# A change to a kernel

A Trainium2 kernel in Tile. Each change is traced through the code before it is run; then its result is given, and at the end why.

## The inputs

From the reference program:

~~~python
D_MODEL = 1024
BATCH = 1
SEQ = 1024
DEPTH = 2
GRID_W = 64
CTX_LEN = 256
EPS = 1e-6
NEG_INF = -1e30
MIX_WIDTH = D_MODEL
A_GROUPS = 4
A_CHUNK = 128
A_WIDTH = MIX_WIDTH // 2
A_GDIM = A_WIDTH // A_GROUPS
B_HEADS = 8
B_WIDTH = MIX_WIDTH - A_WIDTH
B_HDIM = B_WIDTH // B_HEADS
NA_ROWS = 8
NA_COLS = 16
NA_QCB = NA_COLS
NA_KCB = 2 * NA_COLS
C_HEADS = 16
C_KV_HEADS = 4
C_HDIM = D_MODEL // C_HEADS
C_QBLOCK = 128
ROPE_THETA = 10000.0
D_FF = 2816
CONV_W = 3
N_EVEN = (DEPTH + 1) // 2
N_ODD = DEPTH // 2
IN_AB = 2 * A_WIDTH + 3 * B_WIDTH
IN_C = (C_HEADS + 2 * C_KV_HEADS) * C_HDIM
kernel_name = "hybrid_gmlp_natten_gqa_convffn_dit"
_drawn_inputs = setup_inputs
def setup_inputs(seed: int = 0) -> dict:
    key = jax.random.key(seed)
    ks = jax.random.split(key, 24)
    nrm = lambda k, shape, s: jax.random.normal(k, shape, jnp.float32) * s
    return {
        "x": nrm(ks[0], (BATCH, SEQ, D_MODEL), 1.0),
        "c": nrm(ks[1], (BATCH, D_MODEL), 1.0),
        "ctx": nrm(ks[2], (BATCH, CTX_LEN, D_MODEL), 1.0),
        "c_ctx": nrm(ks[3], (D_MODEL,), 1.0),
        "w_ada": nrm(ks[4], (DEPTH, D_MODEL, 6 * D_MODEL), 0.5 * D_MODEL ** -0.5),
        "b_ada": nrm(ks[5], (DEPTH, 6 * D_MODEL), 0.02),
        "norm_g": 1.0 + nrm(ks[6], (DEPTH, 4, D_MODEL), 0.05),
        "w_in_ab": nrm(ks[7], (N_EVEN, D_MODEL, IN_AB), D_MODEL ** -0.5),
        "a_w_s": nrm(ks[8], (N_EVEN, A_GROUPS, A_CHUNK, A_CHUNK), A_CHUNK ** -0.5),
        "a_b_s": 1.0 + nrm(ks[9], (N_EVEN, A_GROUPS, A_CHUNK), 0.1),
        "a_v_g": 1.0 + nrm(ks[10], (N_EVEN, A_WIDTH), 0.05),
        "b_rpb": nrm(ks[11], (N_EVEN, B_HEADS, 2 * NA_ROWS - 1, 2 * NA_COLS - 1), 0.5),
        "w_out_ab": nrm(ks[12], (N_EVEN, MIX_WIDTH, D_MODEL), MIX_WIDTH ** -0.5),
        "w_qkv_c": nrm(ks[13], (N_ODD, D_MODEL, IN_C), D_MODEL ** -0.5),
        "c_q_g": 1.0 + nrm(ks[14], (N_ODD, C_HDIM), 0.05),
        "c_k_g": 1.0 + nrm(ks[15], (N_ODD, C_HDIM), 0.05),
        "w_out_c": nrm(ks[16], (N_ODD, C_HEADS * C_HDIM, D_MODEL), (C_HEADS * C_HDIM) ** -0.5),
        "w_up": nrm(ks[17], (DEPTH, D_MODEL, 2 * D_FF), D_MODEL ** -0.5),
        "conv_w": nrm(ks[18], (DEPTH, CONV_W, 2 * D_FF), CONV_W ** -0.5),
        "conv_b": nrm(ks[19], (DEPTH, 2 * D_FF), 0.02),
        "w_down": nrm(ks[20], (DEPTH, D_FF, D_MODEL), D_FF ** -0.5),
    }
def setup_inputs(seed=0):
    import zlib
    import numpy as np
    out = dict(_drawn_inputs(seed))
    spreads = {}
    factors = {'a_b_s': 2.91, 'a_v_g': 5.235, 'b_rpb': 5.819, 'c_q_g': 8.0, 'c_k_g': 8.0, 'conv_b': 5.538}
    for name, (base, spread) in spreads.items():
        noise = np.random.default_rng([zlib.crc32(name.encode()), seed]).standard_normal(out[name].shape)
        drawn = base * np.exp(spread * noise) if base else spread * noise
        out[name] = __import__('jax').numpy.asarray(drawn.astype(out[name].dtype))
    for name, factor in factors.items():
        out[name] = (out[name] * factor).astype(out[name].dtype)
    return out
~~~

## The kernel

This version passes the check below. Parts that the changes do not touch are left out, as marked.

~~~python
import math
from contextlib import ExitStack, contextmanager
import numpy as np
import concourse.bass as bass
import concourse.tile as tile
from concourse import bass_utils, mybir
F32 = mybir.dt.float32
F32R = mybir.dt.float32r
AF = mybir.ActivationFunctionType
ALU = mybir.AluOpType
AX = mybir.AxisListType
PSUM = bass.MemoryType.PSUM
DRAM = bass.MemoryType.DRAM
P = 128
T = 1024
C = 256
S = T + C
NT = S // P
D = 1024
KD = D // P
# ... lines 21 to 23 left out
NH = DFF // P
HF = 512
# ... lines 26 to 40 left out
class Net:
# ... lines 42 to 48 left out
        self.sp = pool("sp", 4)
        self.dr = pool("dr", 1, space=DRAM)
    def t(self, pool, shape, tag, bufs=None, dt=F32):
        self.n += 1
        kw = {} if bufs is None else {"bufs": bufs}
        return pool.tile(list(shape), dt, tag=tag, name=f"{tag}_{self.n}", **kw)
    def bank(self):
        return self.t(self.b1, [P, 512], "b1")
# ... lines 57 to 67 left out
    def in_order(self, *engines):
        traced = self.nc.cur_bb.bb.instructions
        last = traced[-1]
        yield
        start = next(k for k in reversed(range(len(traced))) if traced[k] is last) + 1
        kinds, before = [e.engine for e in engines], {}
# ... lines 74 to 87 left out
    def split(self, hi, lo, src, hi_eng="s", lo_eng="v"):
        nc = self.nc
        if hi_eng == "s":
            nc.scalar.copy(hi, src)
        else:
            nc.vector.tensor_copy(hi, src)
        if lo_eng == "p":
            nc.gpsimd.tensor_tensor(lo, src, hi.bitcast(F32), op=ALU.subtract)
        else:
            nc.vector.tensor_tensor(lo, src, hi.bitcast(F32), op=ALU.subtract)
    def wload(self, src, shape):
        raw = self.t(self.wp, [P, 1024], "wraw", 3)
# ... lines 100 to 124 left out
        self.ident = c([P, P], "ident")
# ... lines 126 to 130 left out
        self.ones = c([P, 64], "ones")
# ... lines 132 to 153 left out
    def ada_units(self, pool, l, b, bufs, small, acc, turn):
        nc = self.nc
        raw = None
        for k in range(KD + 1):
# ... lines 158 to 162 left out
            if k < KD:
                raw = self.t(pool(), [P, 2048], "awr", bufs)
# ... lines 165 to 170 left out
        pt = turn()
# ... lines 172 to 182 left out
    def steps(self, g, n):
        for _ in range(n):
            next(g, None)
# ... lines 186 to 194 left out
    def gate_row(self, l, which, rows, small):
        nc = self.nc
        q0, off = 2 * which, (3 * which + 2) * D
        raw = self.t(self.dr, [2, D], f"gr{l}{which}")
# ... lines 199 to 233 left out
    def norm_apply(self, batch, xm, mod, ks=range(KD)):
        nc = self.nc
        A, B = mod
# ... lines 237 to 248 left out
    def norm_in(self, segs, xm, mod):
        for batch in self.norm_load(segs):
            self.norm_apply(batch, xm, mod)
# ... lines 252 to 276 left out
    def squares(self, src, ss):
        junk = self.t(self.bj, [P, HF], "bj") if self.junk is None else self.junk
# ... lines 279 to 295 left out
    def unit_rows(self, h, eng="s"):
        ss = self.t(self.sp, [P, 2], "ss2", 8)
# ... lines 298 to 300 left out
        if eng == "s":
# ... lines 302 to 304 left out
    def turned(self, hs, mod, s, put, then=None):
        A, B = mod
        for j0 in range(0, KD, 2):
            ps = self.t(self.bt, [P, 512], "b1")
            for j in (j0, j0 + 1):
                o = ps[:, (j - j0) * 256:(j - j0 + 1) * 256]
                for i, h in enumerate(hs):
                    self.nc.tensor.transpose(o[:, i * P:(i + 1) * P], h[:, j * P:(j + 1) * P], self.ident)
# ... lines 313 to 318 left out
    def split_in_place(self, hi, lo, eng="v"):
        nc = self.nc
        nc.vector.tensor_copy(hi, lo.bitcast(F32))
        (nc.gpsimd if eng == "p" else nc.vector).tensor_tensor(lo, lo.bitcast(F32), hi.bitcast(F32), op=ALU.subtract)
    def xm_turned(self, hs, mod, s, hi, lo):
        self.turned(hs, mod, s, lambda j: self.tmp(), lambda j, x: self.split(hi(j), lo(j), x, "v", "p" if self.junk is not None and j % 2 else "v"))
    def tmp(self):
        if self.junk is not None:
            return self.t(self.pp, [P, 256], "tq", 4)
        self.ntmp = (self.ntmp + 1) % 2
        if self.ntmp:
            self.tm = self.t(self.bm, [P, HF], "bm")
            return self.tm[:, :256]
        return self.tm[:, 256:]
# ... lines 333 to 339 stand in the diff
            self.split(xm[0][k][:, :n], xm[1][k][:, :n], raw[:, :n], "v", eng)
    def out_proj(self, ops, w, groups, gates, src, dst):
        nc = self.nc
        hf = 0
        for tiles in groups:
            ys = {}
            for last in range(2):
                ws = self.wcols(w, hf * HF, HF, KD)
                for t in tiles:
                    ps = self.t(self.by, [P, HF], "by")
                    self.gemm_tok(ps, ops(t), ws)
                    if not last:
                        y, ss = self.t(self.pp, [P, HF], "y", self.yb), self.t(self.sp, [P, 2], "ss2", 8)
                        nc.scalar.copy(y, ps)
# ... lines 354 to 359 left out
    def up_weights(self, l, j, ctx, pool, again=False):
# ... lines 361 to 367 left out
        def part(src):
            hi, lo = self.t(self.wp, [P, 1024], "whi", 4, F32R), self.t(self.wp, [P, 1024], "wlo", 4, F32R)
            n = src.shape[1]
            self.split(hi[:, :n], lo[:, :n], src)
            return [tuple(y[:, c:c + HF].rearrange("p (k n) -> p k n", k=4) for y in (hi, lo)) for c in range(0, n, HF)]
        def sums(i):
            A11, A12, A21, A22 = (r[:, c:c + HF] for r in (load(j), load(NH + j)) for c in (0, HF))
            if i == 1:
                box["s"] = self.t(pool(), [P, 1024], "sw", 1)
            s0, s1 = box["s"][:, :HF], box["s"][:, HF:]
            if i == 1:
                nc.gpsimd.tensor_tensor(s0, A21, A22, op=ALU.add)
                nc.gpsimd.tensor_tensor(s1, s0, A11, op=ALU.subtract)
            else:
                nc.gpsimd.tensor_tensor(s0, A11, A21, op=ALU.subtract)
                nc.gpsimd.tensor_tensor(s1, A12, s1, op=ALU.subtract)
            return part(box["s"])
        def first():
            r = part(load(j))
            if again:
                box.clear()
            return r
        return [first, lambda: sums(1), lambda: sums(2), lambda: part(load(NH + j) if ctx else load(NH + j)[:, HF:])]
    def ffn_up(self, l, ctx, pre, zb, pool, side=None):
        nc = self.nc
        V, G = nc.vector, nc.gpsimd
        add = lambda o, x, y, e=V: e.tensor_tensor(o, x, y, op=ALU.add)
# ... lines 395 to 397 left out
        steps = [self.up_weights(l, j, ctx, pool, 2 <= j < pre) for j in range(NH)]
        ready, state = {}, {}
        X, Xc = {}, []
        def ahead(n):
            while order and len(ready) < n:
                j, i = order.pop(0)
                ready[j, i] = steps[j][i]()
# ... lines 405 to 407 left out
        def product(W, v):
            hi, lo = X[v]
            o = self.t(self.by, [P, HF], "by")
# ... lines 411 to 415 left out
        def plain(Ws):
            o = self.t(self.by, [P, HF], "by")[:, :C]
# ... lines 418 to 431 left out
        def one(j):
# ... lines 433 to 435 left out
            nc.scalar.copy(za[:, HF:], p1)
# ... lines 437 to 451 left out
        def two(j, hook=None):
            za, oa, og, a, d = state.pop(j)
            C11, C12 = za[:, :HF], za[:, HF:]
            S1, S2 = take(j, 1)
            p6 = product(S2, "T2")
            add(C12, p6, C12)
            p5 = product(S1, "T1")
            if hook:
                hook()
            zg = zt()
            C21, C22 = zg[:, :HF], zg[:, HF:]
            nc.scalar.copy(C22, p5)
            S3, S4 = take(j, 2)
            p7 = product(S3, "T3")
            add(C21, p7, C12)
            add(C12, C12, C22, G)
            add(C22, C21, C22, G)
            p3 = product(S4, "B22")
            add(C12, p3, C12)
            if oa is None:
                oa = ot()
                if ctx:
                    conv(oa[:, T:], plain(a), j)
            conv(oa[:, :T], za, j)
            d = d or take(j, 3)
            p4 = product(d[0] if not ctx else d[1], "T4")
            V.tensor_tensor(C21, C21, p4, op=ALU.subtract)
            if og is None:
                og = ot()
                if ctx:
                    conv(og[:, T:], plain(d), NH + j)
            conv(og[:, :T], zg, NH + j)
            nc.scalar.activation(og, og, AF.Silu)
            self.last_gate = V.tensor_tensor(oa, oa, og, op=ALU.mult)
            (nc.scalar if j == NH - 1 and not ctx else nc.sync).dma_start(self.hidD[j], oa[:, :T])
            if ctx:
                c = max(i for i, x in enumerate(self.CUT[:-1]) if x <= j % (NH // 2))
                nc.sync.dma_start(self.hidC[c][j // (NH // 2)][:, :, j % (NH // 2) - self.CUT[c], :], oa[:, T:].rearrange("p (x n) -> p x n", x=2))
        def run(X_, Xc_, hook1, hook2):
# ... lines 491 to 494 left out
            for j in range(NH):
                if j >= pre:
                    one(j)
                if side:
                    self.steps(side, 1 if j % 4 else 2)
                if j == NH - 1:
                    hook1()
                two(j, hook2 if j == NH - 1 else None)
# ... lines 503 to 505 left out
    FORM = {1: ("a11", "b11", None), 2: ("a12", "b21", None), 5: ("a21", "t1", ("a21", "a22", 1)),
            6: ("a21", "t2", ("a21", "a11", 0)), 3: ("a12", "b22", ("a12", "a21", 0)),
            7: ("a11", "t3", ("a22", "a21", 0)), 4: ("a22", "t4", None)}
    def down_sums(self, l, pool):
        nc, w = self.nc, self.a["w_down"][l]
        self.tD[l] = [self.t(self.dr, [P, 2, D], f"tD{l}_{k}") for k in range(NH // 2)]
        sub = lambda o, x, y: nc.gpsimd.tensor_tensor(o, x, y, op=ALU.subtract)
        for k in range(NH // 2):
# ... lines 514 to 520 stand in the diff
            sub(v, v, y)
            yield
# ... lines 523 to 529 stand in the diff
        V, G = nc.vector, nc.gpsimd
        w = self.a["w_down"][l]
        pairs = [(t, t + 4) for t in range(4)] + ([(8, 9)] if ctx else [])
        chunks = [range(x, y) for x, y in zip(self.CUT, self.CUT[1:])]
        res = {}
        cnt = [0, 0, 0]
        def load_b(c, nm):
            f = int(nm[1]) - 1
            res[nm] = []
            for k in chunks[c]:
                x = A()
                if nm[0] == "t":
                    src = self.tD[l][k][:, f % 2, (1 - f // 2) * HF:(2 - f // 2) * HF]
# ... lines 543 to 550 left out
        def load_a(c, nm):
            r, h = int(nm[1]) - 1, int(nm[2]) - 1
            res[nm] = []
            for i, k in enumerate(chunks[c]):
                x = blocks(nm, i)
                nc.sync.dma_start(x, self.hidD[k + h * (NH // 2)][:, r * HF:(r + 1) * HF])
                res[nm].append(x)
            if ctx:
                n = len(chunks[c])
                x = blocks(nm, 4)[:, :n * P]
                nc.sync.dma_start(x.rearrange("p (k n) -> p k n", k=n), self.hidC[c][h][:, r])
                res[nm].append(x)
        def prep(c, nm):
# ... lines 564 to 571 left out
            def weight(i):
                x = self.t(self.wp, [P, 1024], "wlo" if cnt[0] % 2 else "whi", 4, F32R)
                cnt[0] += 1
                self.split(x[:, :HF], x[:, HF:], res[b][i])
                o[1][i] = x[:, :HF], x[:, HF:]
            def hidden(i):
                hi, lo = (x[:, :res[a][i].shape[1]] for x in units(cnt[1]))
                cnt[1] += 1
                self.split(hi, lo, res[a][i])
# ... lines 581 to 583 left out
            sums = [lambda i=i: summed(a, asum, i, G) for i in range(nu)]
            both = lambda f, g: lambda: (f(), g())
            early = [both(f, g) for f, g in zip(early + [lambda: None], sums)]
# ... lines 587 to 591 left out
            m = units.n - units.used
            units.used = nu
            return early + late[:m], late[m:]
        def multiply(o, c, nm, p, k0, k1):
            xs, ws = ops[c, nm]
            n = len(ws)
            for k in range(k0, k1):
# ... lines 599 to 603 left out
        def first():
            for n in range(4):
                weights(n)
        def second():
            load_a(0, "a11")
            for f in sum(prep(*items[0]), []):
                f()
        def run(src, dst, sink):
# ... lines 612 to 614 left out
            def result(r):
                for p in range(len(pairs)):
                    x = rows[r, p] = self.t(self.pp, [P, D], f"y{r}_{p}", 1)
                    for f in range(2):
                        Y[f"{r + 1}{f + 1}", p] = x[:, f * HF:(f + 1) * HF]
# ... lines 620 to 636 left out
            def collect(c, nm, p, o):
                y11, y12, y21, y22 = (Y[q, p] for q in ("11", "12", "21", "22"))
                last = c == len(chunks) - 1
# ... lines 640 to 702 left out
            for n, (c, nm) in enumerate(items):
                weights(n + 4)
                early, late = prep(*items[n + 1]) if n + 1 < len(items) else ([], [])
                last = c == len(chunks) - 1
                np_ = len(pairs)
# ... lines 708 to 739 left out
    def mlp(self, xa, opA, l, ctx, yT, w_out, src, mid, dst, ahead=None, after=None):
# ... lines 741 to 746 left out
        with ExitStack() as e0:
            pool = lambda name, e: e.enter_context(tc.tile_pool(name=f"{name}{l}", reuse_waits="tile", bufs=1))
            xb = pool("xb", e0)
            B = lambda i: self.t(xb, [P, HF], f"xb{i}", 1, F32R)
            with self.banks(out=4, turn=2):
              with self.banks(junk=1, tmp=1):
                with ExitStack() as e1:
                  xb2 = pool("xd", e1)
                  E = lambda dt=F32: self.t(xb2, [P, HF], "xd", 16, dt)
                  with ExitStack() as e2:
# ... lines 757 to 780 left out
                      if l == 0:
                          side = self.ada_queue(lambda: up[0], [(1, b) for b in range(3)], bufs=1, small=lambda tag, p, n: self.t(up[0], [p, n], tag, 1),
                                                acc=lambda: self.t(self.bj, [P, HF], "bj"), turn=lambda: self.t(self.bt, [P, 512], "b1"))
# ... lines 784 to 825 left out
                  blocks = lambda nm, i: self.t(*((xb, [P, HF], f"xb{at[nm] + i}") if nm in at else (self.pp, [P, HF], f"{nm}_{i}")), 1)
                  units = Units(lambda i: B(where[i]), len(where) // 2)
# ... lines 828 to 846 left out
    def even_start(self, segs):
        nc, a, tc = self.nc, self.a, self.tc
        self.tD = {}
        self.es_ts = ExitStack()
        ts = self.es_ts.enter_context(tc.tile_pool(name="ts", reuse_waits="tile", bufs=1, side="right"))
        self.ts = self.down_sums(0, lambda: ts)
# ... lines 853 to 861 left out
        blocks = ((0,1),(1,1),(2,2),(4,2),(6,1),(7,1))
        with tc.tile_pool(name="aw0", reuse_waits="tile", bufs=1) as ap:
            def load(b):
                k0, n = blocks[b]
                res = []
                for h in range(2):
                    raw = self.t(ap, [P, 2048], "awr", 8)[:, :n * 1024].rearrange("p (k n) -> p k n", k=KD)
# ... lines 869 to 871 left out
            def wload(q):
                raw = self.t(self.wp, [P, 1024], "wraw", 3)
                self.w_ld = nc.sync.dma_start(v(raw), a["w_in_ab"][0, q * 256:q * 256 + 256, 0:512].rearrange("(k p) n -> p k n", p=P))
                return raw
            def sums(raws):
                ps = self.t(self.bx, [P, 512], "bx")
                w = raws[0].shape[2]
                for h, raw in enumerate(raws):
                    for k in range(KD):
                        g = k % 4
                        nc.tensor.matmul(ps[32 * g:32 * g + 32, h * w:h * w + w], self.cs[:, k, :], raw[:, k, :],
                                         start=(k < 4), stop=(k >= 4), tile_position=(0, 32 * g))
                rows = self.t(ap, [P, 512], "adar", 2)
                nc.vector.tensor_copy(rows[:, :2 * w], ps[:, :2 * w])
                return rows
            def columns(b, rows):
                k0, n = blocks[b]
                pt = self.bank()
# ... lines 890 to 898 left out
            def multiply(b, os):
                k0, n = blocks[b]
# ... lines 901 to 907 left out
            acc = [self.t(self.b2, [P, 2, 512], "b2") for _ in range(2)]
# ... lines 909 to 934 left out
    def even_in(self, mod, ready, seg1):
# ... lines 936 to 942 left out
        with tc.tile_pool(name="in0", reuse_waits="tile", bufs=1) as ip:
            xms = [self.xm0, self.xm_tiles(ip, 644)]
            ada = self.ada_queue(lambda: ip, [(0, 1), (0, 2)], bufs=2, small=lambda tag, p, n: self.t(self.tp, [P, 650], "t", 6)[:p, :n],
                                 acc=lambda: self.t(self.bx, [P, 512], "bx"), turn=self.bank)
            def part(wts, kind, ns, c):
# ... lines 948 to 986 left out
            def first(ps, c0, w, i0):
                for i in range(2):
                    tmp = self.t(self.tp, [P, 650], "t", 6)[:, :w]
                    nc.scalar.activation(tmp, ps[:, i, :w], AF.Gelu_apprx_tanh)
                    nc.scalar.dma_start(uD[0][i0 + i][:, c0:c0 + w], tmp)
            self.norm_apply(ready[0], xms[0], mod, range(4))
            for i in range(2):
                first(self.u_acc[i], 0, 384, 2 * i)
            self.norm_apply(ready[0], xms[0], mod, range(4, KD))
            rest = self.norm_load(seg1)
            for i0 in (0, 2):
                ps = self.t(self.b2, [P, 2, 512], "b2")
# ... lines 999 to 1001 left out
                first(ps, 384, 256, i0)
# ... lines 1003 to 1005 left out
            for i in range(2):
                part(wu[i:i + 1], "u", [i], 1)
            part(wu[2:], "u", [2, 3], 1)
# ... lines 1009 to 1011 left out
            self.split(ws[:, :, 0, :], ws[:, :, 1, :], wsr)
# ... lines 1013 to 1017 left out
            def gmlp(ps, t):
                vg = self.t(self.tp, [P, 650], "t", 6)[:, :512]
                nc.scalar.activation(vg, ps, AF.Gelu_apprx_tanh)
                st = self.t(self.sp, [P, 6], "bst", 2)
                nc.vector.bn_stats(st, vg)
                mv = self.t(self.sp, [P, 2], "bmv", 2)
# ... lines 1024 to 1029 left out
                self.split(vh, vl, vg)
                def mix():
                    p2 = self.t(self.b2, [P, 4, 256], "b2")
# ... lines 1033 to 1037 left out
                    nc.scalar.copy(sg, p2[:, :, P:])
# ... lines 1039 to 1043 left out
                    for g in range(4):
                        nc.scalar.dma_start(self.yT[g][:, t * P:(t + 1) * P], us[:, g])
                return mix
            wv = self.wcols(a["w_in_ab"][0], 512, 512, KD)
            lag = Lag(2)
            for t in range(NT):
                ps = self.bank()
# ... lines 1051 to 1057 stand in the diff
                ps = self.bank()
                self.gemm_tok(ps, xs(t), wv)
                vv = self.t(self.hp, [P, D], "h", self.hbufs)[:, :512]
                nc.scalar.copy(vv, ps)
                self.steps(ada, 1)
                self.steps(self.ts, 1)
                if t >= 8:
                    nc.scalar.dma_start(self.VD[8 + t], vv)
                    continue
                for w, k0 in enumerate(self.KCOL):
                    for y in (2 * t, 2 * t + 1):
                        nc.scalar.dma_start(self.VD[4 * w + y // 4, y % 4 * 32:y % 4 * 32 + 32], vv[(y % 2) * 64 + k0:(y % 2) * 64 + k0 + 32])
            qk = [(8 + i, "q", i) for i in range(4)] + [(12 + i, "k", i) for i in range(4)]
            for g, grp in enumerate((qk[0::4] + qk[1::4], qk[2::4] + qk[3::4])):
                wts = [wcol(nt) for nt, _, _ in grp]
                for c in range(2):
# ... lines 1074 to 1077 left out
                    for wt, (_, kind, i) in zip(wts, grp):
                        part([wt], kind, [i], c)
                        next(ada, None)
                        self.steps(self.ts, 1)
            for _ in ada:
                pass
    KCOL = (0, 8, 24, 32)
    CASE = (0, 1, 1, 2)
    def na_load(self, np_, p):
        nc = self.nc
        qs, ks = (self.t(np_, [P, S], x, 1) for x in ("qs", "ks"))
        Vs = self.t(np_, [P, 18, P], "Vs", 1)
# ... lines 1090 to 1093 left out
    def even_attn(self, es):
        nc, a, tc = self.nc, self.a, self.tc
        L = 384
        grid = lambda x: x[:, :T].rearrange("p (r c) -> p r c", c=64)
        with tc.tile_pool(name="na", reuse_waits="tile", bufs=2) as np_, self.banks(one=3, two=2, out=1):
            bias = [[self.t(np_, [P, L + C], f"bias{x}{i}", 1) for i in range(6)] for x in range(2)]
# ... lines 1100 to 1106 left out
            units = []
            for p in range(4):
                units += [dict(p=p, t=None, half=f, w=w, case=3 * f + self.CASE[w]) for f, w in ((0, 0), (1, 0), (0, 1), (0, 2), (1, 1), (1, 2), (0, 3), (1, 3))]
                units += [dict(p=p, t=t, half=None, w=None) for t in (8, 9)]
            def scores(u):
                qs, ks, Vs = u["pr"]
                local = u["t"] is None
                f, w = u["half"], u["w"]
                hs = [slice(x * 64, x * 64 + 64) for x in range(2)]
                ps = [self.t(self.b2, [P, 1024], "b2") for _ in hs]
                if local:
                    q = lambda h: qs[h, (4 * f + w) * P:(4 * f + w + 1) * P]
                    k0 = self.KCOL[w]
                    for o, h in zip(ps, hs):
                        nc.tensor.matmul(o[:, 128:512].rearrange("p (r c) -> p r c", c=32), q(h), grid(ks[h])[:, 4 * f:4 * f + 12, k0:k0 + 32], start=True, stop=True)
# ... lines 1122 to 1126 left out
                for x, o in enumerate(ps):
                    ng = self.t(self.sp, [P, 1], "ng", 6)
                    if local:
                        sc = self.t(np_, [P, L + C], "sc", 4)
# ... lines 1131 to 1135 left out
            def exps(u):
                u["pt"] = []
                u["dg"] = self.t(np_, [P, 2, P], "dg", 4)
                local = u["t"] is None
                for x, (sc, ng) in enumerate(u["ex"]):
                    pt = self.t(np_, [P, L + C], "pt", 8)[:, :L + C if local else C]
                    sm = self.t(self.sp, [P, 1], "sm1", 6)
                    ri = self.t(self.sp, [P, 1], "ri", 6)
                    nc.scalar.activation(pt, sc, AF.Exp, bias=ng, scale=-1.0 if local else 1.0, accum_out=sm)
# ... lines 1145 to 1175 stand in the diff
                    for x in range(2):
                        h = slice(x * 64, x * 64 + 64)
                        nc.tensor.matmul(po[h, :P], Vs[:, kt, h], pT[:, x, i, :], start=(i == 0), stop=(i == len(kts) - 1))
                if u["t"] is None:
                    f, w = u["half"], u["w"]
                    v = lambda x: x.rearrange("p (r c) -> p r c", c=16)
                    nc.vector.tensor_tensor(grid(u["ya"])[:, 8 * f:8 * f + 8, 16 * w:16 * w + 16], v(po[:, :P]), v(u["rb"]), op=ALU.mult)
                else:
                    nc.vector.tensor_tensor(u["ya"][:, u["t"] * P:(u["t"] + 1) * P], po[:, :P], u["rb"], op=ALU.mult)
                if u["t"] == 9:
                    nc.sync.dma_start(self.yT[4 + u["p"]], u["ya"])
            pr, xp = self.pr0, None
            pinned = ExitStack()
            pinned.enter_context(self.in_order(nc.tensor, nc.vector, nc.scalar))
            for n in range(len(units) + 3):
                if n < len(units):
                    u = units[n]
                    p, i = u["p"], n % 10
                    if i == 0:
                        ya = self.t(np_, [P, S], "ya", 2)
                        if p:
                            pr = nxt
                        if p < 3:
                            nxt = self.na_load(np_ if p % 2 == 0 else self.n0, p + 1)
                    u["pr"], u["ya"] = pr, ya
                    scores(u)
                    if p < 3:
# ... lines 1203 to 1216 stand in the diff
                    self.es_ts.close()
                    xp = es.enter_context(tc.tile_pool(name="xp", reuse_waits="tile", bufs=1, side="right"))
                    xm = self.xm_tiles(xp)
                if 35 <= n < 42:
                    self.out_load(xm, n - 35, self.yT, 0, HF, self.t(np_, [P, HF], "raw", 2), "pp")
            pinned.close()
            self.out_load(xm, 7, self.yT, 0, HF, self.t(np_, [P, HF], "raw", 2), "v")
        return xp, xm
    def odd_tabs(self):
        nc, a = self.nc, self.a
        x = self.t(self.pp, [P, D], "y0_2", 1)
        gk, gq = x[:, :64], x[:, 64:128]
        tabs = []
        for i, nm in enumerate(("c_k_g", "c_q_g")):
            g = gq if i else gk
            nc.sync.dma_start(g, a[nm][0:1, :].partition_broadcast(P))
            tb = self.t(self.pp, [P, D], f"y0_{i}", 1).rearrange("p (a b c) -> p a b c", a=8, b=2)
            nc.sync.dma_start(tb, a["k_rope"])
            b3 = lambda x: x.rearrange("p (o n) -> p o n", o=1).to_broadcast([P, 8, x.shape[1]])
            nc.vector.tensor_tensor(tb[:, :, 0, :], tb[:, :, 0, :], b3(g), op=ALU.mult)
            nc.vector.tensor_tensor(tb[:, :, 1, 0:32], tb[:, :, 1, 0:32], b3(g[:, 32:64]), op=ALU.mult)
            nc.vector.tensor_tensor(tb[:, :, 1, 32:64], tb[:, :, 1, 32:64], b3(g[:, 0:32]), op=ALU.mult)
            if i:
                nc.vector.tensor_scalar(tb, tb, 0.125, None, op0=ALU.mult)
            tabs.append(tb)
        self.tabs = tabs, gk
    def odd_ahead(self, A, B, mod):
        self.xs1 = {}
        def turn(hs, t0, s, hi, lo):
            self.xm_turned(hs, mod, s, hi, lo)
            for i in range(2):
                c = slice(i * P, (i + 1) * P)
                self.xs1[t0 + i] = [(hi(j)[:, c], lo(j)[:, c]) for j in range(KD)]
# ... lines 1250 to 1257 left out
        def pair(t):
# ... lines 1259 to 1263 left out
            if t0 < 8:
                c = slice((t0 % 4) * P, (t0 % 4 + 2) * P)
                turn([hs[t0], hs[t]], t0, 0, lambda j: op[j][:, c], lambda j: op[KD + j][:, c])
            else:
                x = [x.rearrange("p (x n) -> p x n", x=2) for x in op]
                turn([hs[t0], hs[t]], t0, 1, lambda j: x[j][:, 0], lambda j: x[j][:, 1])
        return sink
    def odd_in(self, xs0, B):
# ... lines 1272 to 1277 left out
        self.vP = self.t(self.dr, [P, 4, NT, 64], "vP")
# ... lines 1279 to 1281 left out
        def rms_rope(ps, nh, tb, g):
# ... lines 1283 to 1286 left out
            nc.scalar.copy(z, ps)
            nc.scalar.activation(sq, ps, AF.Square)
            ms = self.t(self.sp, [P, 8], "ms", 4)
# ... lines 1290 to 1292 left out
            if tb is None:
# ... lines 1294 to 1296 left out
            nc.gpsimd.tensor_tensor(sv[:, :, 0:32], zv[:, :, 32:64], bc(tb[:, 1, 0:32]), op=ALU.mult)
            nc.gpsimd.tensor_tensor(sv[:, :, 32:64], zv[:, :, 0:32], bc(tb[:, 1, 32:64]), op=ALU.mult)
# ... lines 1299 to 1302 left out
        def turn(src, n, dst):
            cnt[1] += 1
            h = self.t(self.pp, [P, D], ("h", "y0_3", "h", "y0_4")[cnt[1] % 4], 2 if cnt[1] % 2 == 0 else 1)[:, :n * P].rearrange("p (a b) -> p a b", a=n)
            for c in range(0, n, 4):
                pk = self.t(self.bt, [P, 4, P], "b1")
                for i in range(4):
                    nc.tensor.transpose(pk[:, i, :].bitcast(F32R), src[c + i], self.identr)
                nc.scalar.copy(h[:, c:c + 4], pk)
            nc.sync.dma_start(dst, h)
# ... lines 1312 to 1328 left out
        def queries(t, wv, qb):
# ... lines 1330 to 1332 left out
            lag.push(lambda: turn([qq[:, h].rearrange("p a b -> p (a b)") for h in range(4)], 4, self.qP[t // 2][:, qb * 4:qb * 4 + 4, (t % 2) * P:(t % 2 + 1) * P]))
        W = a["w_qkv_c"][0]
        wv, wk = self.wcols(W, 1280, 256, KD), self.wcols(W, 1024, 256, KD)
        for ts in (range(4), range(4, NT)):
            for f, w in ((vals, wv), (keys, wk)):
                for t in ts:
# ... lines 1339 to 1344 left out
        for ts in (range(4), range(4, 8)):
            for qb, wq in zip((2, 3), wqs):
                for t in ts:
                    queries(t, wq, qb)
            if ts[0] == 0:
# ... lines 1350 to 1359 left out
    def load_keys(self, pool, kv):
        hi, lo = (self.t(pool, [P, S], f"{tag}_{kv}", 1, F32R) for tag in ("k1", "k2"))
# ... lines 1362 to 1365 left out
        x = self.t(pool, [P, NT, 64], f"Vs_{kv}", 1)
# ... lines 1367 to 1372 left out
    def odd_attn(self, es):
        nc, tc = self.nc, self.tc
        with tc.tile_pool(name="ga", reuse_waits="tile", bufs=2) as gp, self.banks(two=1, turn=3, out=2):
            blocks = [dict(p=p, g=g, q=q) for p in range(4) for g in range(4) for q in range(2)]
            was = lambda n: blocks[n] if 0 <= n < len(blocks) else None
            def begin(b):
                if b["q"] == 0:
                    self.Q = b["Q"] = self.Q if b is blocks[0] else self.load_q(gp, b["p"], 4 * b["g"], 3)
# ... lines 1381 to 1384 left out
                b["q2"] = self.t(gp, [P, 4, P], "q2", 3, F32R)
                nc.sync.dma_start(b["q2"][0:64].bitcast(F32), self.qP[b["p"]][0:64, 4 * b["g"]:4 * b["g"] + 4, c])
                b["ng"] = self.t(self.sp, [P, 4], "ng4", 4)
            def maxima(b, h):
                ps = self.t(self.b2, [P, 1536], "b2")
# ... lines 1390 to 1392 left out
            def rounded(b):
                b["mr"] = self.t(gp, [P, 4], "mr", 2, F32R)
                nc.scalar.copy(b["mr"], b["ng"])
            def shift(b):
                ps = self.t(self.bt, [P, 512], "b1")
                for h in range(4):
                    nc.tensor.matmul(ps[:, h * P:(h + 1) * P], b["mr"][:, h:h + 1].to_broadcast([P, P]), self.identr, start=True, stop=True)
                nc.scalar.copy(b["q2"][64:P], ps[64:P].rearrange("p (h q) -> p h q", h=4))
            def scores(b, k):
                if k == 0:
                    b["pT"] = self.t(gp, [P, NT, 512], "pT", 2)
                ps = self.t(self.bt, [P, 512], "b1")
# ... lines 1405 to 1407 left out
                nc.scalar.activation(b["pT"][:, k], ps, AF.Exp)
            two = lambda x, i: x.rearrange("p (a b q) -> p a b q", a=2, b=2)[:, :, i]
            out = lambda x, i: x[i * 64:i * 64 + 64].rearrange("p (a q) -> p a q", a=2)
            def values(b, k0, k1):
                if k0 == 0:
                    b["po"] = self.t(self.by, [P, 512], "by")
                for k in range(k0, k1):
# ... lines 1415 to 1435 stand in the diff
                ya = self.t(gp, [P, 256], "ya", 4)
                nc.vector.tensor_tensor(ya, b["po"][:, :256], rb, op=ALU.mult)
# ... lines 1438 to 1447 stand in the diff
            for h in range(4):
                maxima(blocks[0], h)
            rounded(blocks[0])
# ... lines 1451 to 1503 stand in the diff
        return self.a["x"][0, t * P:(t + 1) * P, :] if t < 8 else self.a["ctx"][0, (t - 8) * P:(t - 7) * P, :]
    def run(self):
        nc, a, tc, es = self.nc, self.a, self.tc, self.es
        dram = lambda tag, n: [self.t(self.dr, [P, D], f"{tag}{t}") for t in range(n)]
        hM, hF, hG = dram("hM", NT), dram("hF", NT), dram("hG", 8)
        self.yT = [self.t(self.dr, [P, S], f"yT{i}") for i in range(KD)]
        self.yT1 = [self.t(self.dr, [P, T], f"yU{i}") for i in range(KD)]
# ... lines 1511 to 1514 left out
        with self.work(5), self.banks(one=3, two=2, ada=1):
# ... lines 1516 to 1521 left out
        xp, xm0 = self.even_attn(xs)
        def mixer_in(B):
            self.odd_in(xs, B)
        self.mlp(xp, xm0, 0, True, self.yT, a["w_out_ab"][0], self.h0, at(hM), at(hF),
                 self.odd_ahead, mixer_in)
        xs = ExitStack()
        xp, xm0 = self.odd_attn(xs)
        with xs:
            self.mlp(xp, xm0, 1, False, self.yT1, a["w_out_c"][0], at(hF), at(hG), lambda t: self.out[0, t * P:(t + 1) * P, :])
def shape_constants():
    ident = np.eye(P, dtype=np.float32)
# ... lines 1533 to 1539 left out
    return {"k_ident": ident, "k_rope": rope}
def bias_windows(rpb):
    res = []
    for f in range(2):
        for q0, k0 in ((0, 0), (16, 8), (48, 32)):
            qr, qc, kr, kc = np.ix_(8 * f + np.arange(8), q0 + np.arange(16), 4 * f + np.arange(12), k0 + np.arange(32))
# ... lines 1546 to 1584 left out
~~~

## The check

Each version is built for the chip and then run in the instruction-level simulator with its race detector on. The run must end, and the outputs must be finite and agree with the reference within bounds. A version can fail by a data race, a semaphore race, a deadlock, NaN or inf, wrong values, a read of memory that it has not written, or a refusal by the build. The simulator fills memory that was never written with NaN and refuses most reads of bytes that still belong to an earlier tile. Tile gives a tile its slot at its first write; tiles of one tag take their slots in the order in which the code first writes them, while other ready work may be reordered; a deadlock over slots is found when the kernel is built. The race detector takes semaphore waits and drains, with what follows from them, as order. Queue order serves between TensorE's matmuls and transposes, except in the row-tile case below; on another engine it does not order a compute instruction's write after an earlier compute instruction's read, whatever the distance. It also counts as data races, when nothing orders them, two engines on one PSUM bank and 32-partition quadrant, reads included; two matmuls from different row tiles of one tiling mode into one bank and quadrant; and two Pool instructions in which different Q7 cores both read or both write the same 16 partitions, the cores being counted from each operand's start partition. A wait on an engine's compute instruction covers its earlier compute instructions. Most reads of SBUF or PSUM bytes last written under another tensor's name are refused, padding included.

## Change 1, to the kernel above

~~~diff
--- before.py
+++ after.py
@@ -333,7 +333,9 @@
     def out_load(self, xm, k, yT, c0, n, raw, eng):
         nc = self.nc
         nc.sync.dma_start(raw[:, :n], yT[k][:, c0:c0 + n])
-        if eng == "pp":
+        if eng == "sp":
+            self.split(xm[0][k][:, :n], xm[1][k][:, :n], raw[:, :n], "s", "p")
+        elif eng == "pp":
             nc.gpsimd.tensor_scalar(xm[0][k][:, :n], raw[:, :n], 1.0, 1.0, op0=ALU.mult, op1=ALU.mult)
             nc.gpsimd.tensor_tensor(xm[1][k][:, :n], raw[:, :n], xm[0][k][:, :n].bitcast(F32), op=ALU.subtract)
         else:
@@ -514,7 +516,7 @@
             r = self.t(pool(), [P, 2, D], "ts", 1)
             for h in range(2):
                 i = k + h * (NH // 2)
-                nc.sync.dma_start(r[:, h], w[i * P:(i + 1) * P, :])
+                self.tc.keep_in_program_order(nc.sync.dma_start(r[:, h], w[i * P:(i + 1) * P, :]))
             yield
             (x, y), (u, v) = ((r[:, h, :HF], r[:, h, HF:]) for h in range(2))
             sub(y, y, x)
@@ -523,7 +525,7 @@
             sub(x, v, x)
             sub(u, v, u)
             yield
-            nc.sync.dma_start(self.tD[l][k], r)
+            self.tc.keep_in_program_order(nc.sync.dma_start(self.tD[l][k], r))
             yield
     def ffn_down(self, l, ctx, A, blocks, units):
         nc = self.nc
@@ -1051,7 +1053,6 @@
                 self.gemm_tok(ps, xs(t), wv)
                 lag.push(gmlp(ps, t))
                 self.steps(ada, 1)
-                self.steps(self.ts, 1)
             lag.flush()
             wv = self.wcols(a["w_in_ab"][0], 2048, 512, KD)
             for t in range(NT):
@@ -1145,31 +1146,38 @@
                     nc.gpsimd.tensor_tensor(ri, sm, self.mone, op=ALU.pow)
                     nc.gpsimd.tensor_scalar(u["dg"][:, x], self.ident, ri, None, op0=ALU.mult)
                     u["pt"].append(pt)
-            def turns(u):
-                pT = u["pT"] = self.t(np_, [P, 2, 5, P], "pT", 3)
-                n = 5 if u["t"] is None else 2
-                jobs = [(0, 0, 4, "s"), (1, 0, 4, "v"), (0, 4, 5, "s"), (1, 4, 5, "s")] if n == 5 else [(0, 0, 2, "s"), (1, 0, 2, "s")]
-                tail = None
-                for x, b0, b1, e in jobs:
-                    if b1 - b0 == 4:
-                        tb, o = self.bank(), 0
-                    else:
-                        tb = tail = self.bank() if tail is None else tail
-                        o = x * (b1 - b0) * P
-                    for i in range(b0, b1):
-                        nc.tensor.transpose(tb[:, o + (i - b0) * P:o + (i - b0 + 1) * P], u["pt"][x][:, i * P:(i + 1) * P], self.ident)
-                    if b1 - b0 == 4:
-                        (nc.scalar.copy if e == "s" else nc.vector.tensor_copy)(pT[:, x, b0:b1, :], tb.rearrange("p (b q) -> p b q", q=P))
-                m = n % 4
-                nc.scalar.copy(pT[:, :, n - m:n, :], tail[:, :2 * m * P].rearrange("p (x b q) -> p x b q", x=2, b=m))
-            def sums(u):
-                po = u["po"] = self.t(self.by, [P, 512], "by")
-                for x in range(2):
-                    nc.tensor.matmul(po[x * 64:x * 64 + 64, 256:384], self.ones, u["dg"][:, x], start=True, stop=True)
-                u["rb"] = self.t(np_, [P, P], "rb", 2)
-                nc.scalar.copy(u["rb"], po[:, 256:384])
+            def turns(u, v):
+                def sums(o):
+                    if v:
+                        for x in range(2):
+                            nc.tensor.matmul(o[x * 64:x * 64 + 64], self.ones, v["dg"][:, x], start=True, stop=True)
+                        v["rb"] = self.t(np_, [P, P], "rb", 2)
+                copies = [nc.scalar.copy, nc.vector.tensor_copy]
+                if u:
+                    pT = u["pT"] = self.t(np_, [P, 2, 5, P], "pT", 3)
+                    def turn(o, x, b0, b1):
+                        for i in range(b0, b1):
+                            nc.tensor.transpose(o[:, (i - b0) * P:(i - b0 + 1) * P], u["pt"][x][:, i * P:(i + 1) * P], self.ident)
+                    if u["t"] is None:
+                        for x in range(2):
+                            tb = self.bank()
+                            turn(tb, x, 0, 4)
+                            copies[x](pT[:, x, 0:4, :], tb.rearrange("p (b q) -> p b q", q=P))
+                    m, b0 = (1, 4) if u["t"] is None else (2, 0)
+                tb = self.bank()
+                if u:
+                    for x in range(2):
+                        turn(tb[:, x * m * P:], x, b0, b0 + m)
+                full = u and m == 2
+                rb = self.bank() if full else tb
+                o = rb[:, :P] if full else rb[:, 2 * P:3 * P]
+                sums(o)
+                if u:
+                    nc.scalar.copy(pT[:, :, b0:b0 + m, :], tb[:, :2 * m * P].rearrange("p (x b q) -> p x b q", x=2, b=m))
+                if v:
+                    nc.scalar.copy(v["rb"], o)
             def values(u):
-                po = u["po"]
+                po = self.t(self.by, [P, 512], "by")
                 pT, Vs = u["pT"], u["pr"][2]
                 kts = [4 * u["w"] + u["half"] + i for i in range(3)] + [16, 17] if u["t"] is None else [16, 17]
                 for i, kt in enumerate(kts):
@@ -1203,14 +1211,14 @@
                         for c, at in ((0, 2), (3, 3), (1, 5), (4, 7), (2, 8), (5, 9)):
                             if i == at:
                                 load_bias(p + 1, c)
-                if 0 <= n - 2 < len(units):
-                    turns(units[n - 2])
-                if 0 <= n - 3 < len(units):
-                    sums(units[n - 3])
-                    values(units[n - 3])
+                was = lambda i: units[i] if 0 <= i < len(units) else None
+                if n >= 2:
+                    turns(was(n - 2), was(n - 3))
+                if was(n - 3):
+                    values(was(n - 3))
                 if n < len(units):
                     exps(u)
-                if n < 34:
+                if n % 2 and n < 34:
                     self.steps(self.ts, 1 if n < 33 else 99)
                 if n == 34:
                     self.es_na.close()
@@ -1415,21 +1423,18 @@
                     for i in range(2):
                         nc.tensor.matmul(out(b["po"][:, :256], i), self.KV[b["g"]][2][:, k], two(b["pT"][:, k], i), start=(k == 0), stop=(k == NT - 1))
             def sums(b):
-                for i in range(2):
-                    nc.tensor.matmul(out(b["po"][:, 256:], i), self.ones, two(b["acc"][:, 0], i), start=True, stop=True)
+                for x in (b["part"], b["acc"]):
+                    for i in range(2):
+                        nc.tensor.matmul(out(b["po"][:, 256:], i), self.ones, two(x, i), start=(x is b["part"]), stop=(x is b["acc"]))
             def first(b):
                 pT = b["pT"]
-                x = b["part"] = self.t(gp, [P, 512], "part", 2)
+                x = b["part"] = self.t(gp, [P, 512], "part", 3)
                 nc.gpsimd.tensor_tensor(x, pT[:, 0], pT[:, 1], op=ALU.add)
-                for k in (2, 3, 4):
+                for k in range(2, NT - 2):
                     nc.gpsimd.tensor_tensor(x, x, pT[:, k], op=ALU.add)
             def second(b):
-                b["acc"] = self.t(gp, [P, 2, 512], "acc", 2)
-                nc.vector.tensor_tensor(b["acc"], b["pT"][:, 5:7], b["pT"][:, 7:9], op=ALU.add)
-            def third(b):
-                x = b["acc"]
-                for y in (x[:, 1], b["pT"][:, 9], b["part"]):
-                    nc.vector.tensor_tensor(x[:, 0], x[:, 0], y, op=ALU.add)
+                b["acc"] = self.t(gp, [P, 512], "acc", 3)
+                nc.vector.tensor_tensor(b["acc"], b["pT"][:, NT - 2], b["pT"][:, NT - 1], op=ALU.add)
             def result(b):
                 rb = self.t(gp, [P, 256], "rb", 2)
                 nc.vector.reciprocal(rb, b["po"][:, 256:])
@@ -1438,10 +1443,9 @@
                 c0 = (2 * b["p"] + b["q"]) * P
                 for i in range(2):
                     nc.sync.dma_start(self.yT1[2 * b["g"] + i][:, c0:c0 + P], ya[:, i * P:(i + 1) * P])
-            ts = self.down_sums(1, lambda: gp)
             pinned = ExitStack()
             pinned.enter_context(self.in_order(nc.tensor, nc.vector, nc.scalar))
-            xp = None
+            xp, ts = None, self.down_sums(1, lambda: gp)
             begin(blocks[0])
             begin(blocks[1])
             self.load_keys(gp, 2)
@@ -1451,53 +1455,53 @@
             for h in range(2):
                 maxima(blocks[1], h)
             shift(blocks[0])
-            for n in range(len(blocks) + 1):
-                b, b1, b2, last = was(n), was(n + 1), was(n + 2), was(n - 1)
+            for n in range(len(blocks) + 2):
+                b, b1, b2, last, last2 = was(n), was(n + 1), was(n + 2), was(n - 1), was(n - 2)
                 if n == 0:
                     self.load_keys(gp, 3)
                 if b2:
                     begin(b2)
-                self.steps(ts, 2)
                 if n == 29:
                     self.es_g.close()
                     xp = es.enter_context(tc.tile_pool(name="xq", reuse_waits="tile", bufs=1, side="right"))
                     xm = self.xm_tiles(xp)
-                if n >= 29:
-                    for k in range(3 * (n - 29), min(KD, 3 * (n - 28))):
-                        self.out_load(xm, k, self.yT1, 0, HF, self.t(gp, [P, 512], "raw", 2), "pp")
+                self.steps(ts, 1 + n % 2)
                 if b:
                     scores(b, 0)
+                if last2:
+                    sums(last2)
                 if last:
-                    second(last)
                     values(last, 5, NT)
+                if last2:
+                    result(last2)
                 if b1:
                     maxima(b1, 2)
-                if last:
-                    third(last)
                 if b:
                     for k in (1, 2, 3, 4):
                         scores(b, k)
                     first(b)
                 if b1:
                     maxima(b1, 3)
-                    rounded(b1)
                 if b:
                     scores(b, 5)
+                if b1:
+                    rounded(b1)
                 if last:
-                    sums(last)
+                    second(last)
                 if b:
                     values(b, 0, 5)
                 if b1:
                     shift(b1)
                 if b2:
                     maxima(b2, 0)
-                if last:
-                    result(last)
                 if b:
                     for k in (6, 7, 8, 9):
                         scores(b, k)
                 if b2:
                     maxima(b2, 1)
+                if 29 <= n < 33:
+                    for k in (2 * (n - 29), 2 * (n - 29) + 1):
+                        self.out_load(xm, k, self.yT1, 0, HF, self.t(gp, [P, 512], "raw", 2), "sp")
             pinned.close()
         return xp, xm
     def h0(self, t):
~~~

### Trace

**Step 1. The hunks in order.**
- `out_load`: new mode `"sp"`, a ScalarE copy to hi and a GpSimd subtract to lo. It touches `raw` and `xm`.
- `down_sums`: the two loads into `ts` and the store to `tD` go through `keep_in_program_order`.
- `even_in`: one `self.steps(self.ts, 1)` per tile is removed.
- `even_attn`: `turns(u, v)` takes over `sums` for the unit one older. The 1/sum broadcast moves from `po[:, 256:384]` to a `b1` bank. Tags touched include `b1`, `by`, `rb`, `pT`, `pt` and `dg`.
- `even_attn` loop: new calls, and `ts` is stepped only on odd n.
- `odd_attn`: `first` adds k = 2 to 7, `second` makes a [P, 512] `acc`, `third` is gone, and `sums` accumulates two pairs of matmuls. `part` and `acc` get 3 slots.
- `odd_attn` loop: one more trip, `sums` and `result` lag by two, `ts` is stepped 1 or 2 times, and `out_load` moves to the end of trips 29 to 32.

**Step 2. Are the operands of `"sp"` legal?** `split(..., "s", "p")` runs `nc.scalar.copy(hi, src)` and then `nc.gpsimd.tensor_tensor(lo, src, hi.bitcast(F32))`. All of them are SBUF tiles, and hi is written before the subtract reads it. The trips are n = 29..32 with k = 2(n-29) and the next one, so k = 0..7 are each loaded once, matching KD = 8. `xm` is made at n == 29, earlier in the same trip. Nothing is wrong here.

**Step 3. Does the `ts` generator still finish in layer 0?** Each k has four yields, and NH // 2 = 11, so 44 calls of `next` issue everything. `even_in` now gives 10 in the second tile loop and 2·2·4 = 16 in the qk loop, so 26. Odd n from 1 to 31 gives 16 more, which makes 42. At n = 33, `n % 2` holds and 99 steps drain the rest. `self.es_ts.close()` comes at n = 34. In layer 1, n = 0..28 gives 29 + 14 = 43 and n = 29 brings it to 45. All sums are issued. The pinned DMAs follow load, store, load on one slot, which is also the order that the data and the slot need. The body of `keep_in_program_order` is not printed.

**Step 4. `turns(u, v)`, first trip.** At n = 2, u = unit 0 (local) and v = None. Two banks take four transposes each, copied by ScalarE and VectorE. The third bank takes block 4 of each x at columns 0:128 and 128:256. `sums` does nothing and `v["rb"]` is not touched. The copy reads `tb[:, :256]`, exactly what was written.

**Step 5. Middle and last trips.** At n = 10, u = unit 8 (t = 8), so m = 2 and all 512 columns of `tb` are used. `full` is true, so a fresh bank carries the sums in `rb[:, :P]`. At n = 42, u is None; `full = u and m == 2` stops before m is looked up, and `o` is `tb[:, 256:384]`. That block is fully written by the two matmuls on rows 0:64 and 64:128. Three `b1` slots suffice, since the first bank's copy precedes any fourth bank in program order.

**Step 6. Can `start=True` in `sums` damage the transposes in the same bank?** The Trainium skill's PSUM page says that `first_mm` clears bits and not data over the bank and its written quadrants. Nothing accumulates onto the transposed blocks, so their data stays. Both readers of `tb` are ScalarE copies placed after the matmuls in program order, and Tile supplies the PE-to-ACT wait. No second reading engine touches that bank.

**Step 7. Lifetimes of `dg` and `rb`.** `dg` of unit n-3 is read in `turns` before `exps` allocates that of unit n, which needs at most 4 slots. `v["rb"]` is written in trip n and read by `values(was(n - 3))` in the same trip. `po` is written only in the columns that are read, `:P`.

**Step 8. `odd_attn` sums.** The order is part i=0, part i=1 with start, then acc i=0, acc i=1 without. The halves i occupy different quadrants, so neither start clears the other's bits. The start does clear the bits of columns 0:256, but `values(last2, 5, NT)` ended one trip earlier, so no value matmul follows. `po` of block n-2 is freed by `result(last2)` before `values(b, 0, 5)` takes a slot, so two suffice.

**Step 9. `second`.** It reads `b["pT"][:, 8]` and `[:, 9]` of block n-1, written at the end of the preceding trip. `acc` is read by `sums` a trip later, and three slots cover it.

**Step 10. `first`: are all its source slices written?** NT = S // P = 10, so `for k in range(2, NT - 2)` is k = 2, 3, 4, 5, 6, 7. In trip n = 0 the code runs `scores(b, 0)`, then `for k in (1, 2, 3, 4): scores(b, k)`, and then `first(b)` at once. The only writer of a slice is `nc.scalar.activation(b["pT"][:, k], ps, AF.Exp)`. `scores(b, 5)` comes after `maxima(b1, 3)`, and k = 6..9 come after `maxima(b2, 0)`. So at `first(b)` only slices 0 to 4 of the fresh `pT` exist, and the adds for k = 5, 6, 7 read slices with no writer yet.

**Step 11. Could Tile delay those adds until the writes?** Dependencies follow the traced order. The later activation on slice 5 becomes a write after this read and waits for the add, so the wrong order is enforced rather than cured. The former loop `(2, 3, 4)` matched the call's place; the extended one does not. `first` is called directly, without a lag. In trip 0 the bytes are either never written, or written under a tile of an earlier pool such as layer 0's. Later trips reusing one of the two slots meet block n-2's data under an older tile.

**Step 12. Remaining places.** `rounded(b1)` follows `maxima(b1, 3)` and precedes `shift(b1)`, as its data requires. The last trip, n = 33, has only `last2`, and issues its sums and result. Neither offers an earlier fault.

**Step 13. Weighing.** The layer 0 changes trace clean. The certain fault on every schedule is `first(b)` reading `pT[:, 5]` to `pT[:, 7]` before their Exp activations, first in trip 0 of `odd_attn`. The forecast is a refused read of unwritten or foreign bytes. NaN through `part` is the lesser alternative, should those bytes be untouched memory that is let through.

Verdict before the run: it reads memory that it has not written, or goes out of bounds (chance of passing: 3 in 100).

### Result

The version read memory that it had not written, or went out of bounds.

~~~text
RuntimeError: Attempt to read data for sbuf tensor pT_3365_17143 (id: 2381) accessed memory that's potentially conflicting with
  - xb30_2933_14470 (line 54, 
~~~

## Trying a fix

Step 10 found this fault. The refused tensor pT_3365_17143 (id: 2381) fits the unwritten slices 5 to 7 of `pT`; xb30_2933_14470 fits the layer 0 owner that step 11 foresaw. The message is cut after line 54, so which read failed is not shown.

~~~diff
--- before.py
+++ after.py
@@ -1480,5 +1480,4 @@
                     for k in (1, 2, 3, 4):
                         scores(b, k)
-                    first(b)
                 if b1:
                     maxima(b1, 3)
@@ -1498,4 +1497,5 @@
                     for k in (6, 7, 8, 9):
                         scores(b, k)
+                    first(b)
                 if b2:
                     maxima(b2, 1)
~~~

All ten slices now have their Exp before `first(b)` is traced, so the adds up to k = 7 read data. `part` is consumed two trips later, and block n+3 is the first to reuse its slot. `pT` of block n is last read in trip n+1 and its slot returns in trip n+2, so two slots still suffice. No tile or byte is added. The remaining risk is a later fault in the new `sums` or `out_load` order that the stop hid. Chance of passing: 88 in 100.

The patched version passed the check.

The run confirms that with `first(b)` behind all ten `scores` calls the check passes, including the two-trip lag of `sums`; no chip ran it. The patch cures the fault and keeps the longer sum over slices 0 to 7. The adds of slices 0 to 4 are now traced behind the later scores, though they could stay in the middle of the trip. The printed code shows no second place to mend. The other hunks passed only together.

## Why change 1 failed

The deciding rule comes from the check's text: most reads of bytes that still belong to an earlier tile are refused. Before the change, `for k in (2, 3, 4)` fitted the place of the call, and `second` and `third` added slices 5 to 9 one trip later. On a chip the softmax denominators would sum stale bytes, as the code's order shows.

The trace in hindsight. Step 10 decided it, comparing `range(2, NT - 2)` with the slices that `scores` had written at the call. The recounts agree: 4·11 = 44 yields, 26 + 16 = 42 steps before n = 33 in layer 0, and 43 then 45 in layer 1. The result settles the choice that step 11 left open, for the access reported: the bytes carried an earlier tile's name and were not untouched memory. The NaN alternative of step 13 did not come first. Step 3 left the body of `keep_in_program_order` open; the patched version keeps those calls and passed. No second fault showed.

To carry over. When a change widens the range of slices that a helper sums, compare the new range with the slices already written at the helper's call, since Tile follows traced order and does not delay a read until a later write.
